# A change to a kernel

A Trainium2 kernel in raw Bass. Each change is traced through the code before it is run; then its result is given, and at the end why.

## The inputs

From the reference program:

~~~python
D_MODEL = 1024
BATCH = 1
SEQ = 512
DEPTH = 2
DEC_BATCH = 8
DEC_SEQ = 1
PAST_LEN = 1024
PAGE_SIZE = 128
ROPE_THETA = 10000.0
LN_EPS = 1e-5
NEG_INF = -1e30
ALPHA = (2 * DEPTH) ** 0.25
BETA = (8 * DEPTH) ** -0.25
N_EVEN = (DEPTH + 1) // 2
N_ODD = DEPTH // 2
WINDOW = 128
SWA_HEADS = 8
SWA_KV_HEADS = 2
SWA_HEAD_DIM = 64
SWA_GROUP = SWA_HEADS // SWA_KV_HEADS
RET_HEADS = 8
RET_DK = 64
RET_DV = 64
RET_CHUNK = 128
SWA_Q_W = SWA_HEADS * SWA_HEAD_DIM
SWA_KV_W = SWA_KV_HEADS * SWA_HEAD_DIM
RET_QK_W = RET_HEADS * RET_DK
RET_V_W = RET_HEADS * RET_DV
EVEN_SPLITS = (SWA_Q_W, SWA_KV_W, SWA_KV_W, RET_QK_W, RET_QK_W, RET_V_W, RET_V_W)
EVEN_IN_W = SWA_Q_W + 2 * SWA_KV_W + 2 * RET_QK_W + 2 * RET_V_W
EVEN_OUT_W = SWA_Q_W + RET_V_W
MLA_HEADS = 8
MLA_Q_RANK = 256
MLA_KV_RANK = 128
MLA_NOPE = 64
MLA_ROPE = 32
MLA_V = 64
MLA_IN_W = MLA_Q_RANK + MLA_KV_RANK + MLA_ROPE
MLA_ROW_W = MLA_KV_RANK + MLA_ROPE
Q_BLOCK = 128
N_MEM = 256
MEM_HEADS = 4
MOE_TOP_K = 2
~~~

The reference program's inputs, by name, type and shape:

~~~text
x_prompt: float32 [1, 512, 1024]
x_sample: float32 [8, 1, 1024]
mem_prompt: float32 [1, 256, 1024]
cache_swa_k: float32 [1, 8, 128, 2, 64]
cache_swa_v: float32 [1, 8, 128, 2, 64]
state_ret: float32 [1, 8, 8, 64, 64]
cache_mla: float32 [1, 80, 128, 160]
page_table: int32 [8, 8]
cache_mem_k: float32 [2, 8, 256, 4, 64]
cache_mem_v: float32 [2, 8, 256, 4, 64]
w_in_even: float32 [1, 1024, 2816]
swa_sink: float32 [1, 8]
ret_gn_g: float32 [1, 512]
ret_gn_b: float32 [1, 512]
w_out_even: float32 [1, 1024, 1024]
w_in_odd: float32 [1, 1024, 416]
mla_q_norm: float32 [1, 256]
mla_kv_norm: float32 [1, 128]
w_uq: float32 [1, 256, 768]
w_uk: float32 [1, 128, 8, 64]
w_uv: float32 [1, 128, 8, 64]
w_out_odd: float32 [1, 512, 1024]
w_mem_q: float32 [2, 1024, 256]
w_mem_k: float32 [2, 1024, 256]
w_mem_v: float32 [2, 1024, 256]
w_mem_o: float32 [2, 256, 1024]
moe_w_group: float32 [2, 1024, 4]
moe_b_group: float32 [2, 4]
moe_w_router: float32 [2, 1024, 16]
moe_b_router: float32 [2, 16]
moe_w_in: float32 [2, 16, 1024, 512]
moe_w_out: float32 [2, 16, 256, 1024]
ln_g: float32 [2, 3, 1024]
ln_b: float32 [2, 3, 1024]
~~~

## The kernel

This version passes the check below. Parts that the changes do not touch are left out, as marked.

~~~python
from contextlib import ExitStack
import numpy as np
import concourse.bass as bass
from concourse import mybir
F32 = mybir.dt.float32
I32 = mybir.dt.int32
U32 = mybir.dt.uint32
ALU = mybir.AluOpType
ACT = mybir.ActivationFunctionType
AX = mybir.AxisListType
P = 128
D = 1024
# ... lines 13 to 17 left out
NT = 5
# ... lines 19 to 108 left out
    before = np.arange(NE)[None, :] < np.arange(NE)[:, None]
# ... lines 110 to 116 left out
        "c_route": route, "c_zeros": np.zeros((P, D), f),
    }
SWA_BLOCKS = [(n, 4 * kv, 4, 128 if n == 0 else 256) for n in range(4) for kv in range(2)]
MEM_BLOCKS = [(n, 0, 4, 256) for n in range(4)]
MLA_BLOCKS = [(n, h, 2, 128 * (n + 1)) for n in range(4) for h in range(0, 8, 2)]
def sliding_steps(n):
    out = [("S", 0), ("S", 1), ("W", 0)]
    for i in range(n):
        out += [("T", i)] + ([("S", i + 2)] if i + 2 < n else []) + [("W", i + 1), ("O", i)]
    return out
def latent_steps(n):
    out = [("S", 0), ("S", 1), ("samples", 0)]
    for i in range(n):
        out += ([("S", i + 2)] if i + 2 < n else []) + [("T", i)] + ([("O", i - 1)] if i else [])
    return out + [("O", n - 1)]
SWA_WEAVE = [[("qr", 1)], [("qr", 2)], [("qr", 3)], [("kr", 0)], [("kr", 1)], [("kr", 2)], [("kr", 3)],
             [("vr", 0)], []]
SWA_SAMPLE = [("kwT",), ("vr", 1), ("swS",), ("g", 0), ("swT",), ("g", 1), ("vgs",), ("swO",)]
SWA_SAMPLE_ACT = [("kwT",), ("vr", 1), ("swS",), ("g", 0), ("swT",), ("g", 1), ("vgs",), ("raw",), ("swO",)]
RET_WEAVE = {("K", 0): [("memF", 0, 0), ("memF", 0, 1)], ("K", 1): [("mkv", 0, 0)], ("K", 2): [("mkv", 0, 1)], ("K", 3): [("mkT", 0)]}
def alone(i, t):
    return t == 2 and i % 3 == 1
def shared_before(i, t):
    return sum(not alone(n, t) for n in range(i))
def keys(text):
    return [tuple(int(w) if w.isdigit() else w for w in word.split(".")) for word in text.split()]
MEM_PE = [keys("""y.0 skT y.1 sU.0 sU.1 y.2 sU.2 sU.3 retG.3 x.0 x.1 sO x.2 sOt y.3 retG.4 mq.0 mq.1 S.0 x.3 mq.2 S.1 T.0 S.2
                  mq.3 O.0 T.1 S.3 T.2 y.4 kc.0 O.1 T.3 kc.1 O.2 x.4 mo.0 mq.4 mo.1 mqs mo.2 kc.2 ms kc.3 O.3 ms2 mo.3 mT xm.0 mO
                  xm.1 mOs xm.2 mo.4 lg.0 xm.3 lg.1 lg.2 xm.4 rt.0 rt.1 rt.2 lg.3 rt.4 rt.3"""),
          keys("""y.1 x.0 y.2 x.1 y.3 x.2 y.4 mq.0 mq.1 x.3 S.0 S.1 mq.2 mq.3 T.0 S.2 O.0 T.1 mo.0 T.2 x.4 O.1 O.2 mq.4 S.3
                  mo.1 mqs mo.2 kc.0 kc.1 T.3 kc.2 ms kc.3 O.3 ms2 mo.3 mT xm.0 mO xm.1 mOs xm.2 mo.4 lg.0 xm.3 lg.1 lg.2 xm.4 rt.0 rt.1
                  rt.2 lg.3 rt.4 rt.3""")]
MEM_DVE = [keys("""st.0 n.0 st.1 su.0 su.1 n.1 su.2 st.2 su.3 xa.0 n.2 xa.1 so ga.1 xa.2 qz g.4 ga.2 ga.0 st.3 n.3 mx.0 ga.3 sc.0
                   xa.3 mx.1 mx.2 sc.1 sc.2 mx.3 sc.3 st.4 n.4 xa.4 sm.0 sm.1 ga.4 sm.2 nm.0 nm.2 rm nm.1 rsc sm.3 xm.0 nm.3 xm.1
                   sm.4 hb nm.4 xm.3 xm.4"""),
           keys("""qz st.0 n.0 st.1 xa.0 n.1 ga.0 st.2 xa.1 n.2 ga.1 st.3 st.4 n.3 xa.2 n.4 ga.2 xa.3 mx.0 mx.1 ga.3 sc.0 sc.1
                   mx.2 sc.2 sm.0 xa.4 ga.4 nm.0 mx.3 sm.1 sc.3 sm.2 nm.1 nm.2 rm rsc sm.3 xm.0 nm.3 xm.1 sm.4 hb nm.4 xm.3 xm.4""")]
MEM_ACT = [keys("""kst qs tg.3 xa.0 xa.1 xa.2 tg.4 qm.0 qm.1 ex.0 qm.2 xa.3 tc.0 ex.1 ex.2 qm.3 oc.0 tc.1 ex.3 tc.2 kc.0 oc.1 tc.3
                   kc.1 oc.2 xa.4 qr qm.4 qw kc.2 kc.3 oc.3 rex mT mO xm.0 mOs xm.1 xm.2 lc.0 lc.1 lc.2 xm.3 xm.4 lc.3"""),
           keys("""xa.0 xa.1 qm.0 xa.2 qm.1 xa.3 ex.0 ex.1 qm.2 qm.3 tc.0 oc.0 ex.2 tc.1 tc.2 xa.4 oc.1 oc.2 qr ex.3 qm.4 qw kc.0
                   kc.1 tc.3 kc.2 kc.3 oc.3 rex mT mO xm.0 mOs xm.1 xm.2 lc.0 lc.1 lc.2 xm.3 xm.4 lc.3""")]
MEM_POOL = keys("""vm.0 vm.1 vm.2 vm.3 st.0 st.1 st.2 g.4 st.3 st.4 sm.0 sm.1 sm.2 sm.3 sm.4""")
def memory_job(l, name, *rest):
    norm_of = {"y": ("y", 3 * l), "x": ("xT", 3 * l), "mo": ("y", 3 * l + 1), "xm": ("xT", 3 * l + 1), "kc": ("kcT", l), "ms": ("msS", l),
               "S": ("memS", l), "T": ("memT", l), "O": ("memO", l), "mT": ("msT", l), "mO": ("msO", l)}
    if name in ("skT", "retG", "sU", "sO", "sOt"):
        return (name, *rest)
    if name == "rt":
        return (name, l)
    return (*norm_of.get(name, (name, l)), *rest)
PAGE_PE = keys("""pcT.0 pcT.1 pcT.2 pcT.3 pcT.4 pS.0 pcT.5 row.0 pcT.6 pcT.7 pS.1 row.1 pT.0 pTn.0 y.0 pT.1 pTn.1 pO.0 pO.1 pOt""")
PAGE_ACT = keys("""pcT.1 pcT.3 pcT.5 pcT.6 exp.0 exp.1 pT.0 pTn.0 pT.1 pTn.1 pO.0 pO.1""")
# ... lines 169 to 174 stand in the diff
def first_block(e):
    return CAP * e // P
def last_block(e):
    return (CAP * e + CAP - 1) // P
def block_order():
    out = [("X", 0), ("H", 0), ("X", 1)]
    for b in range(BLOCKS_M):
        out += [("H", b + 1)] if b + 1 < BLOCKS_M else []
        out += [("T", b)]
        out += [("X", b + 2)] if b + 2 < BLOCKS_M else []
        out += [("Y", b)]
    return out
LATENT_ACT = keys("""xT.0 sq.1 sq.2 mkV xT.1 sq.3 oin.0 xT.2 oin.1 xT.3 sq.4 oinT.0 oin.2 xT.4 oinT.1 oin.3 oinT.2 oin.4 ukT oinT.3 oinT.4
                       qn.1 qn.3 kn.1 qrT.0 vt.0 qrT.1 vt.1 qrT.2 qrT.3""")
LATENT_PE = [("xT", 2, 0), ("oin", 0), ("xT", 2, 1), ("oi2", 0), ("xT", 2, 2), ("oin", 1), ("xT", 2, 3), ("oinT", 0), ("oin", 2), ("xT", 2, 4), ("oinT", 1),
             ("oin", 3), ("oinT", 2), ("oin", 4), ("ukT",), ("qn", 0), ("oinT", 3), ("kn", 0), ("oinT", 4), ("qn", 1)]
LATENT_JOBS = [key for key in LATENT_PE if key[0] != "oi2" and key not in (("qn", 0), ("oinT", 3), ("kn", 0), ("oinT", 4), ("qn", 1))]
LATENT_JOBS += [("oinT", 3), ("qn", 0), ("oinT", 4), ("kn", 0), ("qn", 1)]
LATENT_QUERIES = keys("""qn.2 qn.3 qrope.0 kn.1 qrope.1 qrT.0 vt.0 qrope.2 qrT.1 vt.1 qrope.3 qrT.2 qrope.4 qrT.3""")
LATENT_GROUPS = [slice(0, P), slice(P, 2 * P), slice(2 * P, 3 * P), slice(3 * P, 416)]
LATENT_ROWS = {2: [0], 3: [1], 4: [2, 3, 4]}
LAST_TILES = [4, 0, 1, 2, 3]
LAST_ADDS = [(4, 0), (0, 0), (1, 0), (4, 1), (0, 1), (2, 0), (1, 1), (3, 0), (2, 1), (3, 1)]
LAST_DVE = [tuple(int(w) if w.isdigit() else w for w in word.split(".")) for word in
            "s.0 u.0 s.1 f.0 u.1 s.2 f.1 u.2 s.3 f.2 u.3 s.4 f.3 u.4 f.4".split()]
COMBINE_DVE = keys("""a.0 b.0 a.1 n.0 b.1 x.0 a.2 b.2 n.1 a.3 n.2 x.1 b.3 x.2 n.3 r.2 a.4 b.4 x.3 n.4 r.3 x.4 r.4""")
def psum_jobs():
    jobs = []
    jobs += [("xT", -1, t) for t in range(NT)]
    jobs += [("qa", j) for j in range(4)] + [("ka",), ("va",)]
    jobs += [("kaTok",), ("qr", 0)]
    for step, i in sliding_steps(len(SWA_BLOCKS)):
        jobs += SWA_WEAVE[i] if step == "W" else [("swa" + step, i)]
    jobs += SWA_SAMPLE
    for n in range(4):
        jobs += [("retS", n), ("retK", n)] + RET_WEAVE.get(("K", n), [])
        jobs += [("retO", n), ("retU", n)] + RET_WEAVE.get(("U", n), [])
        if n:
            jobs += [("retG", n - 1)]
    for l in range(DEPTH):
        if l == 1:
            jobs += [("mkv", 1, 0), ("mkv", 1, 1)] + LATENT_JOBS + LATENT_QUERIES
            for s, i in latent_steps(len(MLA_BLOCKS)):
                jobs += [("ql",), ("qrT", 4)] if s == "samples" else [("mla" + s, i)]
            jobs += [("pkT", 0), ("pkT", 1), ("pN",)] + [("y", 3, *key[1:]) if key[0] == "y" else key for key in PAGE_PE if key[0] != "row"]
            jobs += [("uv",)]
        jobs += [memory_job(l, *key) for key in MEM_PE[l] if key[0] not in ("ms2", "mqs", "mOs") and (key[0] != "rt" or key == ("rt", 0))]
        if l == 0:
            jobs += [("rank", 0), ("table", 0)]
        else:
            jobs += [("rank", 1), ("table", 1)]
        for s, b in block_order():
# ... lines 227 to 229 left out
def decoder_step(nc, io, outs):
# ... lines 231 to 292 left out
        before = held.setdefault(slot, [])
# ... lines 294 to 297 left out
    with ExitStack() as ctx:
# ... lines 299 to 302 left out
        PS = ctx.enter_context(nc.psum_tensor("PS", [P, 4, 1024], F32))
# ... lines 304 to 368 left out
        S = part(4, 64)
# ... lines 370 to 498 left out
        def pair(key):
            return PS[:, J[key] % 4, :]
# ... lines 501 to 548 left out
        ATT = [("swa", i, b) for i, b in enumerate(SWA_BLOCKS)]
# ... lines 550 to 555 left out
        BLOCKS = {"swa": SWA_BLOCKS, "mem0": MEM_BLOCKS, "mem1": MEM_BLOCKS, "mla": MLA_BLOCKS}
        def att_key(kind, step, i):
            return ("mem" + step, int(kind[3]), i) if kind.startswith("mem") else (kind + step, i)
        SCALE = {"swa": 0.125, "mem0": 0.125, "mem1": 0.125, "mla": 96.0 ** -0.5}
# ... lines 560 to 816 left out
                if j == 0:
                    full(pool, ("retO", 3))
                    full(pool, ("retU", 3))
                    pool.memset(q_state, 0.0).then_inc(s["q_state_zero"], 1)
                    pool.wait_ge(s["q_state_zero"], 1)
                pool.tensor_tensor(vmk[32 * j:32 * j + 8, :, :], v_tok[0:8, 4, 128 + j * P:256 + j * P].unsqueeze(1).to_broadcast([8, 8, P]),
                                   small[0:8, 24:32].unsqueeze(2).to_broadcast([8, 8, P]), ALU.mult).then_inc(s["vm_ready"], 1)
                pool.wait_ge(s["vm_ready"], j + 1)
            def tile_power(t):
                power(rstd[0:ROWS[t], t, 0:1])
            steps = {"vm": masked_values, "g": lambda n: power(st[0:8, 16:24]), "st": tile_power, "sm": tile_power}
            for key in MEM_POOL:
                steps[key[0]](*key[1:])
                if key == ("vm", 3):
                    pool.wait_ge(s["stored"], 16 * n_stored[0])
                    pool.nop().then_inc(s["stores_out"], 1)
            for l in range(DEPTH):
                if l == 1:
                    for t in range(NT):
                        pool.wait_ge(s["oin_ready"], t + 1)
                        dst = mla_p[0, 0, t * P:t * P + P] if t < 4 else mla_s[0].rearrange("b s r -> (b s) r")
                        pool.dma_start(dst, rows[0:ROWS[t], t, :]).then_inc(s["rows_out"], 16)
                    full(pool, ("oin", 4))
                    for b in range(SP_REQUESTS, DB):
                        request_pages(pool, b, "late_pages_in")
                    pool.wait_ge(s["x_ready"], NT * 2)
                    load_ln(3)
                    for key in MEM_DVE[1]:
                        if key[0] in ("st", "sm"):
                            steps[key[0]](*key[1:])
                dispatch(l)
                if l == 0:
                    for t in range(NT):
                        power(rms[0:ROWS[t], t % 2, 2:4])
                        if t == 0:
                            memory_out(1)
                    pool.wait_ge(s["stored"], 16 * n_stored[0])
                    pool.nop().then_inc(s["moe_done"], 1)
            pool.wait_ge(s["stored"], 16 * n_stored[0])
        @block.tensor
        def _(pe):
            def open_(key):
                n = J[key]
                if n >= 4:
                    pe.wait_ge(pair_free[n % 4], n // 4)
                return PS[:, n % 4, :]
            def close(mm, key):
                mm.then_inc(pair_full[J[key] % 4], 1)
            def unread_products(o, n, right=ident):
                for _ in range(n):
                    pe.matmul(o, ident[:, :], right[:, 0:o.shape[1]], start=True, stop=True)
            def transpose_x(i, t):
# ... lines 869 to 876 stand in the diff
                    mm = pe.transpose(o[:, chunk_cols(k, r)], by_k[:, k, :], ident[0:r, 0:r])
                close(mm, key)
            def group(q):
                return slice(GROUP * q, GROUP * q + GROUP)
            def quarter(q):
                return {"tile_position": (0, 96)} if q == 3 else {}
            def by_feature(key, lhs, rhs, nk, out_rows=slice(0, P), start=True, last=True):
                o = pair(key)
                for k in range(nk):
                    for h in range(2):
                        mm = pe.matmul(o[out_rows, 512 * h:512 * h + HALF], lhs(k), rhs(k)[:, HALF * h:HALF * h + HALF],
                                       start=(k == 0), stop=(k == nk - 1))
                return mm
            def attention_steps(kind, score, apply):
                blocks = BLOCKS[kind]
                base = A0[kind]
                def step_s(i):
                    key = att_key(kind, "S", i)
                    o = open_(key)
                    close(score(i, o, blocks[i]), key)
                def step_t(i):
                    key = att_key(kind, "T", i)
                    o = open_(key)
                    g, w = blocks[i][2:]
                    if kind == "mla":
                        unread_products(o[:, 896:1024], LATENT_UNREAD[blocks[i][0]])
                    pe.wait_ge(s["probs_ready"], base + i + 1)
                    b = pbuf[:, (base + i) % 2, :].rearrange("p (g w) -> p g w", g=g)
                    for c in range(w // P):
                        for h in range(g):
                            col = (c * g + h) * P
                            mm = pe.transpose(o[:, col:col + P], b[:, h, c * P:c * P + P], ident[:, :])
                    close(mm, key)
                def step_o(i):
                    key = att_key(kind, "O", i)
                    o = open_(key)
                    taken(pe, att_key(kind, "T", i))
                    g, w = blocks[i][2:]
                    v = pT[:, (base + i) % 2, :].rearrange("p (c g q) -> p c g q", g=g, q=P)
                    close(apply(i, o, blocks[i], v), key)
                return {"S": step_s, "T": step_t, "O": step_o}
            def attention(kind, score, apply, order, between=None):
                steps = {**attention_steps(kind, score, apply), "W": between, "samples": between}
                for st_, i in order:
                    steps[st_](i)
            pe.wait_ge(s["ident_in"], 16)
            for t in range(NT):
                transpose_x(-1, t)
            def memory_features(l, m):
                key = ("memF", l, m)
                o = open_(key)
                pe.wait_ge(s["mem_loaded"], 16 * (l + 1))
# ... lines 929 to 968 left out
                landed(pe, name)
                w = wview(name)
                width = cols.stop - cols.start
                for n, t in enumerate(tiles):
                    for k in range(KD):
                        mm = pe.matmul(o[0:ROWS[t], n * width:n * width + width], xT[:, k, tile_cols(t)], w[:, k, cols],
                                       start=(k == 0), stop=(k == KD - 1))
                close(mm, key)
            def chunks(what, i, j):
                name = ("ein", i + j // 2)
                chunk((what, j), name, plain(name, j % 2))
            for j in range(4):
                chunks("qa", 0, j)
            chunk(("ka",), ("ein", 2), plain(("ein", 2), 0))
            tokens(("va",), ("ein", 2), range(NT), slice(P, 2 * P))
            def project(key):
                if key[0] in ("qr", "kr"):
                    chunks(key[0], 3 if key[0] == "qr" else 5, key[1])
                elif key[0] == "vgs":
                    o = open_(key)
                    for k in range(KD):
                        for q in range(4):
                            mm = pe.matmul(o[32 * q:32 * q + 8, 0:256], xT[:, k, tile_cols(4)], wview(("ein", 7 + q))[:, k, :],
                                           start=(k == 0), stop=(k == KD - 1), **quarter(q))
                    close(mm, key)
                else:
                    name = ("ein", 7 + 2 * ("vr", "g").index(key[0]) + key[1])
                    tokens(key, name, range(4), slice(0, 256))
            key = ("kaTok",)
            o = open_(key)
            pe.wait_ge(s["rope_done"], 5)
            pe.wait_ge(s["keys_copied"], 1)
            for kv in range(2):
                pe.transpose(o[:, 64 * kv:64 * kv + 64], kaD[0:64, kv, 384:512], ident[0:64, 0:64])
                mm = pe.transpose(o[0:8, 128 + 64 * kv:192 + 64 * kv], kaD[0:64, kv, 512:520], ident[0:64, 0:64])
            close(mm, key)
            taken(pe, ("va",))
            def swa_score(i, o, blk):
                n, h0, g, w = blk
                k0 = max(n - 1, 0) * P
                o = o.rearrange("p (g w) -> p g w", g=g)
                for h in (0, 2, 1, 3):
                    b, c = 64 * (h % 2), (h0 + h) // 2
                    mm = pe.matmul(o[:, bank_pos(h), 0:w], qaT[b:b + 64, c, n * P:n * P + P],
                                   kaD[b:b + 64, h0 // 4, k0:k0 + w], start=True, stop=True)
                return mm
            def swa_apply(i, o, blk, v):
                n, h0, g, w = blk
                t0 = max(n - 1, 0)
                for b in range(2):
                    for c in range(w // P):
                        mm = pe.matmul(o[64 * b:64 * b + 64, 0:256], v_tok[:, t0 + c, 16 * h0:16 * h0 + 64],
# ... lines 1021 to 1026 stand in the diff
            attention("swa", swa_score, swa_apply, sliding_steps(len(SWA_BLOCKS)), between)
            pe.wait_ge(s["cache_in"], 16 * 2 * DB)
            pe.wait_ge(s["newk_in"], 16 * 16)
            def window_keys():
                key = ("kwT",)
                o = open_(key)
                for b in range(DB):
                    mm = pe.transpose(o[:, b * P:b * P + P], Kw[:, b, :], ident[:, :])
                close(mm, key)
            def window_scores():
                key = ("swS",)
                o = open_(key)
                taken(pe, ("kwT",))
                for b in range(DB):
                    q, i = b % 4, b // 4
                    mm = pe.matmul(o[32 * q:32 * q + 32, i * P:i * P + P], qw[:, b, :], pbuf[:, 0, b * P:b * P + P], start=True, stop=True,
                                   **quarter(q))
                close(mm, key)
            n_rows = [0]
            def window_probs_back():
                key = ("swT",)
                o = open_(key)
                n_rows[0] += 1
                pe.wait_ge(s["row_probs"], n_rows[0])
                for i in range(2):
                    mm = pe.transpose(o[:, i * P:i * P + P], sRw[:, i, :], ident[:, :])
                close(mm, key)
            def window_outputs():
                key = ("swO",)
                o = open_(key)
                taken(pe, ("swT",))
                for kv in range(2):
                    for b in range(DB):
                        for h in range(2):
                            c0 = 32 * (b % 4) + 4 * kv + h
                            mm = pe.matmul(o[64 * h:64 * h + 64, 16 * kv + b:16 * kv + b + 9:8],
                                           Vw[:, b, 64 * kv:64 * kv + 64], pTw[:, b // 4, c0:c0 + 3:2], start=True, stop=True)
                close(mm, key)
            steps = {"kwT": window_keys, "swS": window_scores, "swT": window_probs_back, "swO": window_outputs}
            for key in SWA_SAMPLE:
                if key[0] in steps:
                    steps[key[0]]()
                else:
                    project(key)
            pe.wait_ge(s["rope_done"], 13)
            taken(pe, ("vr", 1))
            def ret_gated(n):
                key = ("retG", n)
                o = open_(key)
                r = ROWS[n]
                if n == 2:
                    unread_products(o[:, 896:1024], 8)
                pe.wait_ge(s["gated_ready"], n + 1)
                for j in range(4):
                    mm = pe.transpose(o[:, j * r:j * r + r], o_t[0:r, n % 2, j * P:j * P + P], ident[0:r, 0:r])
                close(mm, key)
                if n == 3:
                    unread_products(o[:, 896:1024], 8)
            for n in range(4):
                cols = tile_cols(n)
                key = ("retS", n)
                o = open_(key)
                for h in (0, 2, 4, 6, 1, 3, 5, 7):
                    b, c = 64 * (h % 2), h // 2
                    k = 512 * (h % 2) + c * P
                    mm = pe.matmul(o[:, k:k + P], krT[b:b + 64, c, cols], qrT[b:b + 64, c, cols], start=True, stop=True)
                close(mm, key)
                key = ("retK", n)
                o = open_(key)
                for c in range(4):
                    mm = pe.transpose(o[:, c * P:c * P + P], krT[:, c, cols], ident[:, :])
                close(mm, key)
                for step in RET_WEAVE.get(("K", n), []):
# ... lines 1100 to 1105 stand in the diff
                    mm = pe.matmul(o[:, k:k + 64], retP[:, 4 * (h % 2) + h // 2, :], v_tok[:, n, 128 + 64 * h:192 + 64 * h],
                                   start=(h < 2), stop=(n == 0 and h > 5), skip_group_check=True)
                if n:
                    taken(pe, ("retU", n - 1))
                    pe.wait_ge(s["qd_ready"], n)
                    for h in range(8):
                        b, c = 64 * (h % 2), h // 2
                        k = 512 * (h % 2) + 64 * c
                        mm = pe.matmul(o[:, k:k + 64], qd[b:b + 64, c, :], S[b:b + 64, c, :],
                                       start=False, stop=(h > 5), skip_group_check=True)
                close(mm, key)
                key = ("retU", n)
                o = open_(key)
                taken(pe, ("retK", n))
                for c in range(4):
                    mm = pe.matmul(o[:, c * P:c * P + P], kd[:, c * P:c * P + P], v_tok[:, n, 128 + c * P:256 + c * P],
                                   start=True, stop=True)
                close(mm, key)
                for step in RET_WEAVE.get(("U", n), []):
                    memory_steps[step[0]](*step[1:])
                if n:
                    ret_gated(n - 1)
            def sample_keys():
                key = ("skT",)
                o = open_(key)
                for c in range(4):
                    mm = pe.matmul(o[32 * c:32 * c + 8, 0:P], krT[:, c, 512:520], ident[:, :], start=True, stop=True, **quarter(c))
                close(mm, key)
            def state_updates(j):
                if j % 2 == 0:
                    return
                pairs = [(i, open_(("sU", i))) for i in (j - 1, j)]
                taken(pe, ("skT",))
                pe.wait_ge(s["vm_ready"], j + 1)
                for h in range(2):
                    last = []
                    for i, o in pairs:
                        rows_ = slice(32 * i, 32 * i + 8)
                        last.append(pe.matmul(o[:, 512 * h:512 * h + 512], ks_tok[rows_, 0:P], vmk[rows_, 4 * h:4 * h + 4, :], start=True, stop=True,
                                              **({"tile_position": (96, 0)} if i == 3 else {})))
                for (i, o), mm in zip(pairs, last):
                    close(mm, ("sU", i))
# ... lines 1148 to 1153 stand in the diff
                    for q in range(4):
                        mm = pe.matmul(o[32 * q:32 * q + 32, 512 * i:512 * i + 256], q_state[:, 4 * i + q, :], Ss[:, 4 * i + q, :, :],
                                       start=True, stop=True, **quarter(q))
                close(mm, key)
# ... lines 1158 to 1163 stand in the diff
                        at_ = SAMPLE_OF + 8 * (2 * i + par)
                        mm = pe.matmul(o[0:8, 256 * par:256 * par + 256], small[:, at_:at_ + 8], o_state[:, i, :, :], start=(i == 0), stop=(i == 1))
                close(mm, key)
            def out_part(i, k, t):
                if i % 3 == 1:
                    return qmT[:, k, tile_cols(t)]
                if i or k >= 4:
                    return oT[:, k, tile_cols(t)]
                return o_swa[k // 2][:, k % 2, tile_cols(t)] if t < 4 else o_swa_s[:, k, :]
            def out_proj(i, t, pieces, last):
                taken(pe, last)
                key = ("y", i, t)
                o = open_(key)
                if t == NT - 1:
                    for n, name in enumerate(pieces):
                        landed(pe, name)
                        w = wview(name)
                        for k in range(2):
                            for q in range(4):
                                mm = pe.matmul(o[32 * q:32 * q + 8, 0:256], out_part(i, 2 * n + k, t), w[:, k, 256 * q:256 * q + 256],
                                               start=(n == 0 and k == 0), stop=(n == len(pieces) - 1 and k == 1), **quarter(q))
                    close(mm, key)
                    return
                for h in range(2):
                    for n, name in enumerate(pieces):
                        landed(pe, name)
                        w = wview(name)
                        for k in range(2):
                            mm = pe.matmul(o[0:ROWS[t], 512 * h:512 * h + 512], out_part(i, 2 * n + k, t),
                                           w[:, k, 512 * h:512 * h + 512], start=(n == 0 and k == 0),
                                           stop=(n == len(pieces) - 1 and k == 1))
                close(mm, key)
            retention_tail = {"skT": sample_keys, "retG": ret_gated, "sU": state_updates, "sO": state_output, "sOt": state_output_back}
            def memory_stage(l):
                pieces = [("out", l, i) for i in range(2 if l else 4)]
                def project(t):
                    out_proj(3 * l, t, pieces, (("uv",) if t == NT - 1 else ("mlaO", 4 * t + 3)) if l else ("retG", t))
                def queries(t):
                    key = ("mq", l, t)
                    o = open_(key)
                    taken(pe, ("xT", 3 * l, t))
                    landed(pe, ("mq", l))
                    w = wview(("mq", l))
                    if t == NT - 1:
                        for k in range(KD):
                            q, n = k % 4, GROUP if k < KD - 1 else 2 * DB
                            mm = pe.matmul(o[32 * q:32 * q + n, 0:256], x_flat[:, k * T + 504:k * T + 504 + n], w[:, k, :],
                                           start=(k < 4), stop=(k >= 4), **quarter(q))
                        mm.then_inc(s["queries_full"], 1)
                        return
                    r = ROWS[t]
                    for j in range(2):
                        for k in range(KD):
# ... lines 1217 to 1249 left out
                    close(mm, key)
                def sample_scores(bank):
                    key = ("msS", l)
                    if bank == 0:
                        open_(key)
                        pe.wait_ge(s["q_wide_ready"], l + 1)
                    scores = pair(key)
                    for g in (2 * bank, 2 * bank + 1):
                        taken(pe, ("kcT", l, g))
                    for hc in range(2):
                        for b in range(4 * bank, 4 * bank + 4):
                            r0 = 32 * (b % 4)
                            mm = pe.matmul(scores[r0:r0 + 32, 512 * bank:512 * bank + 256], q_wide[:, hc, b, :],
                                           KcT[:, (b // 2) % 2, b % 2, hc, :], start=(hc == 0), stop=(hc == 1), **quarter(b % 4))
                    if bank:
                        close(mm, key)
                    else:
                        mm.then_inc(s["first_scores"], 1)
                def probs_back():
                    key = ("msT", l)
                    o = open_(key)
                    n_rows[0] += 1
                    pe.wait_ge(s["row_probs"], n_rows[0])
                    for bank in range(2):
                        for c in range(2):
                            col = (2 * bank + c) * P
                            mm = pe.transpose(o[:, col:col + P], sRm[:, bank, c * P:c * P + P], ident[:, :])
                    close(mm, key)
                def sample_outputs():
                    key = ("msO", l)
                    o = open_(key)
                    taken(pe, ("msT", l))
                    pe.wait_ge(s["vc_in"], 16 * DB * (l + 1))
                    for i in range(2):
                        for c in range(2):
                            for q in range(4):
                                mm = pe.matmul(o[32 * q:32 * q + 32, 256 * i:256 * i + 256], pTm[:, i, c, 32 * q:32 * q + 32], Vc[:, 4 * i + q, c, :],
                                               start=(c == 0), stop=(c == 1), **quarter(q))
                    mm.then_inc(s["outputs_full"], 1)
                def outputs_by_head():
                    key = ("msO", l)
                    pe.wait_ge(s["output_rows"], l + 1)
                    for i in range(2):
                        for h in range(4):
                            c0 = 512 + 8 * (h // 2) + 4 * i
                            mm = pe.matmul(pair(key)[64 * (h % 2):64 * (h % 2) + 64, c0:c0 + 4], sRm[:, i, 64 * h:64 * h + 64], ident[:, h:h + 97:32],
                                           start=True, stop=True)
                    close(mm, key)
                def memory_out(t):
                    out_proj(3 * l + 1, t, [("mo", l)], ("memO", l, t) if t < 4 else ("msO", l))
                def logits(t):
                    key = ("lg", l, t)
# ... lines 1302 to 1307 stand in the diff
                        mm = pe.matmul(o[32 * q:32 * q + 32, 0:ROWS[t]], wr[:, l, k, :], xT[:, k, tile_cols(t)],
                                       start=(k < 4), stop=(k >= 4), **quarter(q))
                    close(mm, key)
                def logits_back(t):
                    key = ("rt", l)
                    o = open_(key) if t == 0 else pair(key)
                    if t == NT - 1:
                        taken(pe, ("xT", 3 * l + 1, t))
# ... lines 1316 to 1321 stand in the diff
                        close(mm, key)
                steps = {**retention_tail, "y": project, "x": lambda t: transpose_x(3 * l, t), "mq": queries, "mqs": sample_queries,
                         **attention_steps(f"mem{l}", score, apply), "kc": cache_keys, "ms": lambda: sample_scores(0),
                         "ms2": lambda: sample_scores(1), "mT": probs_back, "mO": sample_outputs, "mOs": outputs_by_head, "mo": memory_out,
                         "xm": lambda t: transpose_x(3 * l + 1, t), "lg": logits, "rt": logits_back}
                for key in MEM_PE[l]:
                    steps[key[0]](*key[1:])
            def experts(l):
                key = ("rank", l)
                o = open_(key)
                routes = route.rearrange("p a n -> p (a n)")
                pe.wait_ge(s["route_in"], 16)
                pe.matmul(o[:, 0:NT * NE], route[:, 1, :], small[:, FIRST_SLOT:FIRST_SLOT + NT * NE], start=True, stop=False)
                unread_products(o[:, 768:1024], 2, routes)
                pe.wait_ge(s["picks_ready"], l + 1)
                new = picked[:, 4:, :].rearrange("p t e -> p (t e)")
                pe.matmul(o[:, 0:NT * NE], route[:, 0, :], new, start=False, stop=False)
                pe.wait_ge(s["so_far_ready"], l + 1)
                pe.matmul(o[:, 0:NT * NE], route[:, 1, :], so_far.rearrange("p t e -> p (t e)"), start=False, stop=True).then_inc(s["rank_ready"], 1)
# ... lines 1341 to 1347 stand in the diff
                        if v == 0 and n % NT == 0:
                            pe.wait_ge(s["places_ready"], 2 * l + n // NT + 1)
                        mm = pe.matmul(o[32 * q:32 * q + 32, 512 * v:512 * v + P], hot_block[:, v, n, :], hot_place[:, n, :],
                                       start=(n < 4), stop=(n >= 2 * NT - 4), **quarter(q))
                    mm.then_inc(s[signal], 1)
                def block_table(v):
# ... lines 1354 to 1363 stand in the diff
                    by_k = src.rearrange("p (f k) -> p k f", k=KD)
                    for k in range(KD):
                        mm = pe.transpose(o[:, k * P:k * P + P], by_k[:, k, :], ident[:, :])
                        if halfway and k == KD // 2 - 1:
                            mm.then_inc(halfway, 1)
                    return mm
                def hidden(o, w, xT_, halfway=None, second_half=None):
                    for k in range(KD):
                        if second_half and k == KD // 2:
                            step_x(1)
                            taken(pe, second_half)
                        for q in range(4):
                            mm = pe.matmul(o[group(q), 0:512], xT_[:, k, group(q)], w(q, k), start=(k == 0), stop=(k == KD - 1),
                                           **quarter(q))
                        if halfway and k == KD // 2 - 1:
                            mm.then_inc(halfway, 1)
                    return mm
                def units_to_features(o, a):
                    for c in range(2):
                        mm = pe.transpose(o[:, c * P:c * P + P], a[:, c * P:c * P + P], ident[:, :])
                    return mm
                def output(o, w, a, halfway=None):
                    for h in range(2):
                        if h and halfway:
                            mm.then_inc(halfway, 1)
                        for c in range(2):
                            for q in range(4):
                                mm = pe.matmul(o[group(q), 512 * h:512 * h + 512], a[:, c, group(q)], w(q)[:, c, 512 * h:512 * h + 512],
                                               start=(c == 0), stop=(c == 1), **quarter(q))
                    return mm
                def step_x(b):
                    key = ("moeX", l, b)
                    o = open_(key)
                    if b == 0:
                        unread_products(o[:, 768:1024], 3 if l else 4, routes)
                    pe.wait_ge(xs_in[b % 3], 16 * uses(BLOCKS_M, 3, l, b))
                    close(rows_to_features(o, xs[:, b % 3, :], None if b else s["half_turned"]), key)
                def step_h(b):
                    key = ("moeH", l, b)
                    o = open_(key)
                    if b:
                        taken(pe, ("moeX", l, b))
                    else:
                        pe.wait_ge(s["half_gained"], l + 1)
                    of = block_experts(b)
                    for c in range(2):
                        for e in sorted(set(of)):
                            landed(pe, ("wi", l, e, c))
                    close(hidden(o, lambda q, k: wview(("wi", l, of[q], k // 4))[:, k % 4, :], xsT[:, b % 2, :, :], s["half_hidden"],
                                 None if b else ("moeX", l, 0)), key)
                def step_t(b):
                    key = ("moeT", l, b)
# ... lines 1416 to 1503 left out
            def latent_attention():
# ... lines 1505 to 1512 left out
                def oin(t, halves_of_it=range(2)):
                    key = ("oin", t)
                    if halves_of_it[0] == 0:
                        o = open_(key)
                        if t == 0:
                            unread_products(o[:, 896:1024], 6)
# ... lines 1519 to 1582 left out
                def q_rope_back(t):
                    key = ("qrT", t)
                    o = open_(key)
                    if t in (2, 3):
                        unread_products(o[:, 896:1024], 3)
# ... lines 1588 to 1619 left out
                                       start=False, stop=True, **({"tile_position": (b, 0)} if b == 96 else {}))
# ... lines 1621 to 1638 left out
                wide = lambda r0: {"tile_position": (0, 96)} if r0 == 96 else {}
# ... lines 1640 to 1724 left out
        def score_view(kind, i):
            g, w = BLOCKS[kind][i][2:]
            return pair(att_key(kind, "S", i)).rearrange("p (g w) -> p g w", g=g)[:, :, 0:w]
# ... lines 1728 to 1741 left out
        def _(act):
# ... lines 1743 to 1836 left out
            def attention_steps(kind):
                base = A0[kind]
                blocks = BLOCKS[kind]
                def exps(i):
# ... lines 1841 to 1843 left out
                    if kind == "swa":
# ... lines 1845 to 1849 left out
                    free(ins, att_key(kind, "S", i))
                def probs_turned(i):
                    cols = blocks[i][2] * blocks[i][3]
                    take(att_key(kind, "T", i), pT[:, (base + i) % 2, 0:cols], lambda o: o[:, 0:cols])
                def outputs(i):
                    n, h0, g, w = blocks[i]
                    if kind == "mla":
                        take(att_key(kind, "O", i), oT[:, h0 // 2, tile_cols(n)], lambda o: o[:, 0:P])
                    elif kind == "swa":
                        take(att_key(kind, "O", i), o_swa[h0 // 4][:, :, tile_cols(n)],
                             lambda o: o[:, 0:256].rearrange("p (c q) -> p c q", c=2))
                    else:
                        take(att_key(kind, "O", i), qmT[:, :, tile_cols(n)],
                             lambda o: o[:, 0:256].rearrange("p (c q) -> p c q", c=2))
                return exps, probs_turned, outputs
            def sliding_attention(between):
                exps, probs_turned, outputs = attention_steps("swa")
# ... lines 1867 to 1923 left out
            for n in range(4):
                for at_ in ("K", "U"):
                    for key in RET_WEAVE.get((at_, n), []):
# ... lines 1927 to 2143 left out
        def _(dve):
# ... lines 2145 to 2187 left out
            def attention_steps(kind):
                base = A0[kind]
                blocks = BLOCKS[kind]
                def maxima(i):
# ... lines 2192 to 2194 left out
                    full(dve, att_key(kind, "S", i))
                    v = score_view(kind, i)
                    if kind == "swa":
# ... lines 2198 to 2202 left out
                    if kind == "swa":
# ... lines 2204 to 2210 left out
                def scale(i):
                    m = (base + i) % 2
                    g = blocks[i][2]
                    taken(dve, att_key(kind, "S", i))
                    rsum = rowsum[:, m, 0:g]
                    if kind == "swa":
# ... lines 2217 to 2223 left out
            def sliding_attention(between):
                maxima, scale = attention_steps("swa")
# ... lines 2226 to 2256 left out
            def window_rows_softmax():
# ... lines 2258 to 2261 left out
                link(dve.scalar_tensor_tensor(st[:, 0:2], st[:, 24:26], SCALE["swa"], sink, ALU.mult, ALU.max))
# ... lines 2263 to 2791 left out
            def project_latents(t):
                if t == 2:
                    dve.wait_ge(s["odd_in"], 32)
                for n in LATENT_ROWS.get(t, []):
# ... lines 2796 to 2841 left out
~~~

## The check

Each version is built for the chip and then run in the instruction-level simulator with its race detector on. The run must end, and the outputs must be finite and agree with the reference within bounds. A version can fail by a data race, a semaphore race, a deadlock, NaN or inf, wrong values, a read of memory that it has not written, or a refusal by the build. The simulator fills memory that was never written with NaN and refuses most reads of bytes that still belong to an earlier tile.

## Change 1, to the kernel above

~~~diff
--- before.py
+++ after.py
@@ -169,6 +169,7 @@
 PAGE_DVE = keys("""pcT.0 pcT.2 pcT.4 max.0 pcT.7 scale.0 ga.2.0 ga.2.1 max.1 ga.3.0 scale.1 ga.3.1 ga.4.0 ga.4.1""")
 LATENT_GAINS = {12: (0, 0), 13: (0, 1), 14: (1, 0), 15: (1, 1)}
 LATENT_UNREAD = [4, 3, 1, 0]
+TURN_UNREAD = {(0, 1): 2, (0, 2): 3, (1, NT - 1): 4, (4, NT - 1): 4, (2, 0): 5}
 SP_REQUESTS = 5
 def block_experts(b):
     return [(4 * b + q) // 3 for q in range(4)]
@@ -869,8 +870,7 @@
                 key = ("xT", i, t)
                 o = open_(key)
                 r = ROWS[t]
-                if i % 3 == 1 and t == NT - 1:
-                    unread_products(o[:, 896:1024], 4)
+                unread_products(o[:, 896:1024], TURN_UNREAD.get((i, t), 0))
                 pe.wait_ge(x_in[t], 16) if i < 0 else wait_normed(pe, i, t)
                 by_k = x[0:r, t, :].rearrange("p (f k) -> p k f", k=KD)
                 for k in range(KD):
@@ -1021,6 +1021,8 @@
                                        v[:, c, 2 * b:2 * b + 2, :], start=(c == 0), stop=(c == w // P - 1))
                 return mm
             def between(n):
+                if n == 2:
+                    unread_products(pair(att_key("swa", "O", 0))[:, 896:1024], 4)
                 for key in SWA_WEAVE[n]:
                     project(key)
             project(("qr", 0))
@@ -1100,6 +1102,8 @@
                     memory_steps[step[0]](*step[1:])
                 key = ("retO", n)
                 o = open_(key)
+                if n == 0:
+                    unread_products(o[:, 896:1024], 5)
                 taken(pe, ("retS", n))
                 for h in range(8):
                     k = 512 * (h % 2) + 64 * (h // 2)
@@ -1148,6 +1152,7 @@
             def state_output():
                 key = ("sO",)
                 o = open_(key)
+                unread_products(o[:, 896:1024], 3)
                 taken(pe, ("sU", 3))
                 pe.wait_ge(s["q_state_ready"], 1)
                 for i in range(2):
@@ -1158,6 +1163,7 @@
             def state_output_back():
                 key = ("sOt",)
                 o = open_(key)
+                unread_products(o[:, 896:1024], 2)
                 taken(pe, ("sO",))
                 for par in range(2):
                     for i in range(2):
@@ -1302,6 +1308,8 @@
                     o = open_(key)
                     pe.wait_ge(s["router_in"], 16 * 8)
                     pe.wait_ge(s["wr_zero"], 1)
+                    if t == 1:
+                        unread_products(o[:, 896:1024], 4)
                     taken(pe, ("xT", 3 * l + 1, t))
                     for k in range(KD):
                         q = k % 4
@@ -1316,6 +1324,8 @@
                         for k in range(KD):
                             pe.matmul(o[0:DB, t * 32:t * 32 + 20], xT[:, k, tile_cols(t)], wr[:, l, k, 0:20], start=(k == 0), stop=(k == KD - 1))
                         return
+                    if t == 0:
+                        unread_products(o[:, 896:1024], 2)
                     taken(pe, ("lg", l, t))
                     mm = pe.matmul(o[:, t * 32:t * 32 + 20], logitT[:, tile_cols(t)], small[:, SELECT:SELECT + 20], start=True, stop=True)
                     if t == NT - 2:
@@ -1341,7 +1351,7 @@
                 close(pe.matmul(o[:, 512:512 + NT * NE], route[:, 1, :], new, start=True, stop=True), key)
                 key = ("table", l)
                 o = open_(key)
-                unread_products(o[:, 768:1024], 3, routes)
+                unread_products(o[:, 768:1024], 5, routes)
                 def block_sums(v, signal):
                     for n in range(2 * NT):
                         q = n % 4
@@ -1354,10 +1364,13 @@
                     n = (2 - v) * BLOCKS_M
                     return pe.matmul(o[:, 512 * v + 256:512 * v + 256 + n], table_rows[:, v, :], small[:, SELECT:SELECT + n], start=True, stop=True)
                 block_sums(0, "dest_sums")
+                unread_products(o[:, 768:1024], 1, routes)
                 pe.wait_ge(s["dest_rows"], l + 1)
                 block_table(0).then_inc(s["dest_table"], 1)
+                unread_products(o[:, 768:1024], 1, routes)
                 pe.wait_ge(s["gates_ready"], l + 1)
                 block_sums(1, "gate_sums")
+                unread_products(o[:, 768:1024], 1, routes)
                 pe.wait_ge(s["gate_rows"], l + 1)
                 close(block_table(1), key)
                 def rows_to_features(o, src, halfway=None):
~~~

### Trace

1. The hunks, in order. Every added instruction is `unread_products(o, n, right)`, which issues n TensorE matmuls with `start=True, stop=True`, no wait and no increment. `PS` is [128, 4, 1024] fp32, so a pair is two banks: columns 0:512 and 512:1024. Columns 896:1024 and 768:1024 lie in the second bank.
- New table `TURN_UNREAD`.
- `transpose_x`: counts come from the table. (1,4) and (4,4) keep 4; (0,1), (0,2), (2,0) are new with 2, 3, 5.
- `between(2)`: 4 products into `pair(("swaO", 0))`, with no `open_`.
- `retO` 0: 5 products after `open_`.
- `sO`: 3 after `open_`. `sOt`: 2 after `open_`.
- `lg` t=1: 4 after `open_`.
- `rt` t=0: 2 after `open_`.
- `table`: 3 becomes 5; three single products at 768:1024 after `block_sums(0)`, `block_table(0)` and `block_sums(1)`.

2. Operands. `ident[:, :]` is SBUF, awaited by `pe.wait_ge(s["ident_in"], 16)` before the first job; the output is 128 fp32 columns inside one bank. `routes` is awaited by `route_in` at the top of `experts`, and `right[:, 0:256]` fills 768:1024, also inside one bank. No semaphore count changes, so no new wait cycle or count mismatch can arise.

3. `transpose_x`. The products follow `o = open_(key)`, which waits `pair_free[n % 4] >= n // 4`, so the previous reader has freed the pair. For t = 0, 1, 2 the transposes `o[:, chunk_cols(k, r)]` then follow. The Trainium skill, "PSUM — Partial Sum Buffer", states that matmuls start and complete in program order, so the transposes land later and `close` on the last one covers the products. `ROWS` and `chunk_cols` are left out. A transpose belongs to no open accumulation group here.

4. `between(2)`: is the pair of ("swaO", 0) free when the products land? `sliding_steps(8)` runs S0, S1, W0, then T0, S2, W1, O0, then T1, S3, W2, O1. With `SWA_WEAVE[0..2]` one job each and J(S0) = a: S1 a+1, qr1 a+2, T0 a+3, S2 a+4, qr2 a+5, O0 a+6, T1 a+7, S3 a+8, qr3 a+9, O1 a+10. The jobs before S0 number 5 + 4 + 2 + 2 = 13, so a = 13 and O0 is job 19, pair 3, banks 6 and 7. The next job on pair 3 is 23, O1, opened after W2. No other job owns the pair at W2, and qr1 (job 15) was freed when O0 opened.

5. At W2, O0 is closed and ScalarE may be taking it: `take(att_key(kind, "O", i), o_swa[...], lambda o: o[:, 0:256]...)`. TensorE has no `taken(pe, ("swaO", 0))` at that point: step T1 waits on T0's pair and `probs_ready`, S3 on S2's pair. Whether those imply the take of O0 depends on ScalarE's order, which is left out. The read is columns 0:256, bank 6; the products write 896:1024, bank 7. Different banks do not collide, and no byte is shared. `swa_apply` writes only 0:256, so O1's groups in bank 6 keep their bits, and O1's close covers the products for later users.

6. `retO` 0. After the products, the loop writes `k = 512 * (h % 2) + 64 * (h // 2)` with `start=(h < 2)`. h=0 starts bank 0 at 0:64; h=1 starts bank 1 at 512:576 and clears the whole bank's bits, those set at 896:1024 included; h=3, 5, 7 write 576:768 on clear bits and overwrite. The products precede every group, so nothing accumulates onto them.

7. `sO` writes `512*i : 512*i+256` with `start=True` throughout; `sOt` writes 0:512, bank 0, in groups with `start=(i == 0)`. The products at 896:1024 come first and overlap neither. `lg` 1 accumulates into `o[32q:32q+32, 0:ROWS[t]]`, bank 0, with starts at k<4, one per quadrant; bank 1 holds only the products. All three follow `open_`.

8. `rt`. The PE order is rt.0, rt.1, rt.2, lg.3, rt.4, rt.3; only t=0 opens. The products precede all outputs, which sit at `t*32 : t*32+20`, at most column 148, bank 0. The close at t = 3 comes last, so readers start after them.

9. `table`, bank 0 side. `block_sums(0)` accumulates at 0:128 and signals `dest_sums`; its reader then works in bank 0 while the first new product writes bank 1. `block_table(0)` writes from column 256 and signals `dest_table`; that reader is again in bank 0 beside the second product in bank 1. The second product clears bank 1's bits before `block_sums(1)`, whose n<4 matmuls start each quadrant afresh at 512:640. These two additions are clean.

10. `table`, third product. `block_sums(1, "gate_sums")` ends with `mm.then_inc(s[signal], 1)` on output `512*v : 512*v + P` = 512:640, bank 1. The passing code's next PE line was `pe.wait_ge(s["gate_rows"], l + 1)`, and then `block_table(1)` reads `table_rows[:, 1, :]` from SBUF. TensorE cannot read PSUM, so between `gate_sums` and `gate_rows` ScalarE or VectorE copies 512:640 out of bank 1; that copy's line is left out. The new product stands before the `gate_rows` wait and writes all 128 partitions of 768:1024, the same bank. It is released by the same event as the copy: the end of `block_sums(1)`.

11. Is anything ordering the two? The product has no wait, and the increment the reader waits on is attached to the earlier matmul, not to the product. The reader's `gate_rows` increment is awaited only after the product is issued. The PSUM page of the Trainium skill states that any two engines on one bank and quadrant at once collide even on disjoint columns, and that guarding must be by bank, not address. The bytes are disjoint (512:640 against 768:1024) and `block_table(1)` later overwrites 768:768+`BLOCKS_M` with `start=True`, so values in a byte model would be right; the fault is the unordered bank access. The bits cleared by the product belong to a finished group.

12. Weighing. Steps 2 to 9 close on printed lines; `between(2)` is unordered with its reader but in the other bank. Step 10 leaves a TensorE write and another engine's read of one bank with no semaphore between them, on every schedule, first in `experts(0)`. The remaining doubt is whether the detector judges PSUM by bank or by byte, on which the Trainium skill does not say. The forecast is a data race, a PSUM bank conflict on the `table` pair's second bank after `gate_sums`.

Verdict before the run: it fails with a data race (chance of passing: 30 in 100).

### Result

The version failed with a data race.

~~~text
PsumBankConflict: PSUM bank conflict (core 0): Activation READ(PS) and the earlier PE WRITE(PS) both use PSUM bank 1, partitions 0-31, and nothing orders them: the earlier instruction is PE instruction #1388 and engine Activation is only synchronized with PE instructions through #1387.
Prior Instruction I-4651 :  PE Matmult out=[dt.float32@PS_set+768:[[4096, 128], [1, 256]]] in=[dt.float32@qdec_set:[[512, 128], [1, 256]], dt.float32@ident_set:[[128, 128], [1, 128]]] start_tensor_calc=True stop_tensor_calc=True tile_size=(128, 128) tile_position=(0, 0) 
Current Instruction I-10046 : ACT Activation wait:S[gate_sums]>=1 out=[dt.float32@arena_set+12014:[[20928, 128], [1, 128]]] in=[dt.float32@PS_set+512:[[4096, 128], [1, 128]], 0, 1, 0] func=ActivationFunctionType.Copy  update:S[gate_rows]++1
~~~

## Trying a fix

Steps 10 and 11 found this fault. The message's PE #1388 is the product on +768; the Activation read of +512:640 waits only for `gate_sums`, whose increment sits on #1387. Both use bank 1, and the third single product in `experts` follows that increment.

~~~diff
--- before.py
+++ after.py
@@ -1368,8 +1368,7 @@
                 pe.wait_ge(s["dest_rows"], l + 1)
                 block_table(0).then_inc(s["dest_table"], 1)
-                unread_products(o[:, 768:1024], 1, routes)
+                unread_products(o[:, 768:1024], 2, routes)
                 pe.wait_ge(s["gates_ready"], l + 1)
                 block_sums(1, "gate_sums")
-                unread_products(o[:, 768:1024], 1, routes)
                 pe.wait_ge(s["gate_rows"], l + 1)
                 close(block_table(1), key)
~~~

Both products now precede `block_sums(1)`, so the increment of `gate_sums` covers them before the Activation read of bank 1. The `dest_table` result stays in bank 0, apart from them. The product count is unchanged and no semaphore changes. The other added products follow `open_` or write the bank that no reader is using. The remaining risk is a second conflict the first one hid, in a left-out reader. Chance of passing: 89 in 100.

The patched version passed the check.

The run confirms that moving the product ahead of `block_sums(1)` cures the fault; the patched version was not run on a chip. The count of products stays, but the filler between `gate_sums` and `gate_rows` is given up. "The `dest_table` result stays in bank 0" leaned on the left-out `BLOCKS_M`, and "the bank that no reader is using" on left-out readers.

## Why change 1 failed

The rule is in the Trainium skill, "PSUM — Partial Sum Buffer": two engines must be kept apart per bank and quadrant, not per address. Before the change, TensorE's next write to the bank was `block_table(1)`, which the `gate_rows` wait holds back until the copy is done.

A chip would be harmed if the two overlap: that page reports `PSUM_COLLISION`, status 1004 and wrong reads even on disjoint columns (not run for this kernel).

The trace in hindsight. Steps 10 and 11 decided it. The message settles that the detector judges by bank, that the reader is ScalarE, and, by its wait for a count of 1, that it happens in `experts(0)`. It also bears out the unprinted copy that step 10 inferred.

Step 12 is false in "Steps 2 to 9 close on printed lines": step 3 rested on the left-out `chunk_cols` and `ROWS`, step 4 on the left-out `J`, and step 9 on `BLOCKS_M` and the unprinted readers of `dest_sums` and `dest_table`. The trace named no second fault, and the patched version keeps the other additions, `between(2)` included.

To carry over. When a filler matmul is added after a matmul that signals another engine, check whether its PSUM bank is the one that the signalled reader reads. Two engines' accesses to disjoint columns in the same bank and quadrant must still be ordered, here by a semaphore between them.
